# mLSTM score matmuls moved to split float32r keys and queries, with the phase's SBUF layout reordered to hold them

A Trainium2 kernel in raw Bass, reviewed for correctness before it was run.

## The reference

~~~python
import jax, jax.numpy as jnp
from jax import lax
import numpy as np
D_MODEL = 2048
BATCH = 1
SEQ = 512
DEPTH = 1
POOL_WIDTH = D_MODEL // 2
POOL_WINDOWS = (2, 4, 8, 16)
N_POOL_GROUPS = len(POOL_WINDOWS)
POOL_GROUP_DIM = POOL_WIDTH // N_POOL_GROUPS
MLSTM_WIDTH = D_MODEL
MLSTM_HEADS = 8
MLSTM_HEAD_DIM = MLSTM_WIDTH // MLSTM_HEADS
CHUNK = 128
N_EXPERTS = 16
EC_CAPACITY_FACTOR = 2
EXPERT_FF = D_MODEL // 2
N_GATE_COLS = 4 * MLSTM_HEADS
COL_POOL = 0
COL_Q = COL_POOL + POOL_WIDTH
COL_K = COL_Q + MLSTM_WIDTH
COL_V = COL_K + MLSTM_WIDTH
COL_O = COL_V + MLSTM_WIDTH
COL_IF = COL_O + MLSTM_WIDTH
COL_GP = COL_IF + N_GATE_COLS
COL_GM = COL_GP + D_MODEL
N_IN = COL_GM + D_MODEL
DEEPNORM_ALPHA = (2.0 * DEPTH) ** 0.25
DEEPNORM_BETA = (8.0 * DEPTH) ** -0.25
LN_EPS = 1e-5
GN_EPS = 1e-6
kernel_name = "pool_mlstm_ec_moe_deepnorm_encoder"
def layer_norm(x, g, b):
    xf = x.astype(jnp.float32)
    mu = jnp.mean(xf, axis=-1, keepdims=True)
    var = jnp.mean(jnp.square(xf - mu), axis=-1, keepdims=True)
    return ((xf - mu) * lax.rsqrt(var + LN_EPS) * g.astype(jnp.float32) + b.astype(jnp.float32)).astype(x.dtype)
def pool_mixer(u, w_grp, scale):
    bsz, seq, _ = u.shape
    t = jnp.arange(seq)
    ug = u.astype(jnp.float32).reshape(bsz, seq, N_POOL_GROUPS, POOL_GROUP_DIM)
    outs = []
    for grp, win in enumerate(POOL_WINDOWS):
        xg = ug[:, :, grp]
        cs = jnp.concatenate([jnp.zeros((bsz, 1, POOL_GROUP_DIM), jnp.float32),
                              jnp.cumsum(xg, axis=1)], axis=1)
        lo = jnp.clip(t - win // 2, 0, seq)
        hi = jnp.clip(t + win // 2, 0, seq)
        cnt = (hi - lo).astype(jnp.float32)[None, :, None]
        diff = (cs[:, hi] - cs[:, lo]) / cnt - xg
        outs.append(jnp.einsum('bsc,ce->bse', diff.astype(u.dtype), w_grp[grp]))
    return jnp.concatenate(outs, axis=-1) * scale
def mlstm_scan(q, k, v, log_i, log_f):
    bsz, nh, seq, dh = q.shape
    nc = seq // CHUNK
    def chunks(a):
        a = a.reshape((bsz, nh, nc, CHUNK) + a.shape[3:])
        return jnp.moveaxis(a, 2, 0)
    lower_tri = jnp.tril(jnp.ones((CHUNK, CHUNK), dtype=bool))
    def step(carry, xs):
        c_st, n_st, m_st = carry
        qc, kc, vc, ic, fc = xs
        b = jnp.cumsum(fc, axis=-1)
        g = b[..., -1]
        dmat = b[..., :, None] - b[..., None, :] + ic[..., None, :]
        dmat = jnp.where(lower_tri, dmat, -jnp.inf)
        inter = b + m_st[..., None]
        m_t = jnp.maximum(inter, jnp.max(dmat, axis=-1))
        a_mat = jnp.einsum('bhtk,bhsk->bhts', qc, kc) * jnp.exp(dmat - m_t[..., None])
        w_inter = jnp.exp(inter - m_t)
        num = (jnp.einsum('bhts,bhsv->bhtv', a_mat, vc)
               + w_inter[..., None] * jnp.einsum('bhvk,bhtk->bhtv', c_st, qc))
        den = jnp.sum(a_mat, axis=-1) + w_inter * jnp.einsum('bhk,bhtk->bht', n_st, qc)
        h = num / jnp.maximum(jnp.abs(den), jnp.exp(-m_t))[..., None]
        a_log = g[..., None] - b + ic
        m_new = jnp.maximum(g + m_st, jnp.max(a_log, axis=-1))
        decay = jnp.exp(g + m_st - m_new)
        wa = jnp.exp(a_log - m_new[..., None])
        c_new = decay[..., None, None] * c_st + jnp.einsum('bhsv,bhsk->bhvk', vc * wa[..., None], kc)
        n_new = decay[..., None] * n_st + jnp.einsum('bhs,bhsk->bhk', wa, kc)
        return (c_new, n_new, m_new), h
    carry0 = (jnp.zeros((bsz, nh, dh, dh), jnp.float32),
              jnp.zeros((bsz, nh, dh), jnp.float32),
              jnp.zeros((bsz, nh), jnp.float32))
    _, hs = lax.scan(step, carry0, (chunks(q), chunks(k), chunks(v), chunks(log_i), chunks(log_f)))
    return jnp.moveaxis(hs, 0, 2).reshape(bsz, nh, seq, dh)
def mlstm_mixer(q, k, v, o, gate_pre, b_if, norm_w):
    bsz, seq, _ = q.shape
    def heads(a):
        return a.astype(jnp.float32).reshape(bsz, seq, MLSTM_HEADS, MLSTM_HEAD_DIM).transpose(0, 2, 1, 3)
    qh = heads(q) * (MLSTM_HEAD_DIM ** -0.5)
    kh = heads(k)
    vh = heads(v)
    gts = (gate_pre.astype(jnp.float32) + b_if.astype(jnp.float32)).transpose(0, 2, 1)
    i_f, f_f, i_b, f_b = jnp.split(gts, 4, axis=1)
    h_fwd = mlstm_scan(qh, kh, vh, i_f, jax.nn.log_sigmoid(f_f))
    flip = lambda a: jnp.flip(a, axis=2)
    h_bwd = flip(mlstm_scan(flip(qh), flip(kh), flip(vh), flip(i_b), flip(jax.nn.log_sigmoid(f_b))))
    h = h_fwd + h_bwd
    mu = jnp.mean(h, axis=-1, keepdims=True)
    var = jnp.mean(jnp.square(h - mu), axis=-1, keepdims=True)
    hn = ((h - mu) * lax.rsqrt(var + GN_EPS)).transpose(0, 2, 1, 3).reshape(bsz, seq, MLSTM_WIDTH)
    hn = hn * norm_w.astype(jnp.float32)
    return (jax.nn.sigmoid(o.astype(jnp.float32)) * hn).astype(q.dtype)
def expert_choice_moe(x, w_router, w_gate, w_up, w_down):
    bsz, seq, dm = x.shape
    cap = EC_CAPACITY_FACTOR * seq // N_EXPERTS
    aff = jax.nn.softmax((x @ w_router).astype(jnp.float32), axis=-1)
    gate, idx = lax.top_k(aff.transpose(0, 2, 1), cap)
    xe = jax.vmap(lambda xb, ib: xb[ib])(x, idx)
    hid = (jax.nn.silu(jnp.einsum('becd,edf->becf', xe, w_gate))
           * jnp.einsum('becd,edf->becf', xe, w_up))
    y = jnp.einsum('becf,efd->becd', hid, w_down) * gate[..., None].astype(x.dtype)
    return jax.vmap(lambda ib, yb: jnp.zeros((seq, dm), y.dtype)
                    .at[ib.reshape(-1)].add(yb.reshape(-1, dm)))(idx, y)
def setup_inputs(seed: int = 0) -> dict:
    key = jax.random.key(seed)
    ks = jax.random.split(key, 20)
    f32 = jnp.float32
    nrm = lambda k, shape, s: jax.random.normal(k, shape, f32) * s
    x = jax.random.normal(ks[0], (BATCH, SEQ, D_MODEL), f32)
    w_in = nrm(ks[1], (DEPTH, D_MODEL, N_IN), D_MODEL ** -0.5)
    i_bias = nrm(ks[2], (DEPTH, MLSTM_HEADS), 0.1)
    f_bias = jnp.linspace(3.0, 6.0, MLSTM_HEADS, dtype=f32)[None, :] + nrm(ks[3], (DEPTH, MLSTM_HEADS), 0.1)
    i_bias_b = nrm(ks[4], (DEPTH, MLSTM_HEADS), 0.1)
    f_bias_b = jnp.linspace(3.0, 6.0, MLSTM_HEADS, dtype=f32)[None, :] + nrm(ks[5], (DEPTH, MLSTM_HEADS), 0.1)
    b_if = jnp.concatenate([i_bias, f_bias, i_bias_b, f_bias_b], axis=-1)
    w_pool_grp = nrm(ks[6], (DEPTH, N_POOL_GROUPS, POOL_GROUP_DIM, POOL_GROUP_DIM), POOL_GROUP_DIM ** -0.5)
    pool_scale = 1.0 + nrm(ks[7], (DEPTH, POOL_WIDTH), 0.1)
    w_pool_up = nrm(ks[8], (DEPTH, POOL_WIDTH, D_MODEL), POOL_WIDTH ** -0.5)
    mlstm_norm_w = 1.0 + nrm(ks[9], (DEPTH, MLSTM_WIDTH), 0.02)
    w_mlstm_up = nrm(ks[10], (DEPTH, MLSTM_WIDTH, D_MODEL), MLSTM_WIDTH ** -0.5)
    w_out = nrm(ks[11], (DEPTH, D_MODEL, D_MODEL), D_MODEL ** -0.5 * DEEPNORM_BETA)
    ln1_g = 1.0 + nrm(ks[12], (DEPTH, D_MODEL), 0.02)
    ln1_b = nrm(ks[13], (DEPTH, D_MODEL), 0.02)
    w_router = nrm(ks[14], (DEPTH, D_MODEL, N_EXPERTS), D_MODEL ** -0.5)
    w_gate = nrm(ks[15], (DEPTH, N_EXPERTS, D_MODEL, EXPERT_FF), D_MODEL ** -0.5)
    w_up = nrm(ks[16], (DEPTH, N_EXPERTS, D_MODEL, EXPERT_FF), D_MODEL ** -0.5)
    w_down = nrm(ks[17], (DEPTH, N_EXPERTS, EXPERT_FF, D_MODEL), EXPERT_FF ** -0.5 * DEEPNORM_BETA)
    ln2_g = 1.0 + nrm(ks[18], (DEPTH, D_MODEL), 0.02)
    ln2_b = nrm(ks[19], (DEPTH, D_MODEL), 0.02)
    return {"x": x, "w_in": w_in, "b_if": b_if, "w_pool_grp": w_pool_grp, "pool_scale": pool_scale,
            "w_pool_up": w_pool_up, "mlstm_norm_w": mlstm_norm_w, "w_mlstm_up": w_mlstm_up,
            "w_out": w_out, "ln1_g": ln1_g, "ln1_b": ln1_b, "w_router": w_router,
            "w_gate": w_gate, "w_up": w_up, "w_down": w_down, "ln2_g": ln2_g, "ln2_b": ln2_b}
def reference(x, w_in, b_if, w_pool_grp, pool_scale, w_pool_up, mlstm_norm_w, w_mlstm_up,
              w_out, ln1_g, ln1_b, w_router, w_gate, w_up, w_down, ln2_g, ln2_b):
    for layer in range(DEPTH):
        wl = w_in[layer]
        proj = lambda lo, hi: x @ wl[:, lo:hi]
        pool_in = proj(COL_POOL, COL_Q)
        q = proj(COL_Q, COL_K)
        k = proj(COL_K, COL_V)
        v = proj(COL_V, COL_O)
        o = proj(COL_O, COL_IF)
        gate_pre = proj(COL_IF, COL_GP)
        gp = jax.nn.sigmoid(proj(COL_GP, COL_GM))
        gm = jax.nn.sigmoid(proj(COL_GM, N_IN))
        y_pool = pool_mixer(pool_in, w_pool_grp[layer], pool_scale[layer]) @ w_pool_up[layer]
        y_mlstm = mlstm_mixer(q, k, v, o, gate_pre, b_if[layer], mlstm_norm_w[layer]) @ w_mlstm_up[layer]
        mix = (gp * y_pool + gm * y_mlstm) @ w_out[layer]
        x = layer_norm(DEEPNORM_ALPHA * x + mix, ln1_g[layer], ln1_b[layer])
        ffn = expert_choice_moe(x, w_router[layer], w_gate[layer], w_up[layer], w_down[layer])
        x = layer_norm(DEEPNORM_ALPHA * x + ffn, ln2_g[layer], ln2_b[layer])
    return x
_drawn_inputs = setup_inputs
def setup_inputs(seed=0):
    import zlib
    import numpy as np
    out = dict(_drawn_inputs(seed))
    spreads = {}
    factors = {'mlstm_norm_w': 8.0, 'ln1_g': 2.69, 'ln1_b': 2.706, 'ln2_g': 2.84, 'ln2_b': 2.912}
    for name, (base, spread) in spreads.items():
        noise = np.random.default_rng([zlib.crc32(name.encode()), seed]).standard_normal(out[name].shape)
        drawn = base * np.exp(spread * noise) if base else spread * noise
        out[name] = __import__('jax').numpy.asarray(drawn.astype(out[name].dtype))
    for name, factor in factors.items():
        out[name] = (out[name] * factor).astype(out[name].dtype)
    return out
~~~

## The kernel before

This version passed the check below.

Parts that the change does not touch are left out, as marked.

~~~python
from contextlib import ExitStack
import concourse.bass as bass
from concourse import mybir
from concourse.alu_op_type import AluOpType as ALU
F32 = mybir.dt.float32
F32R = mybir.dt.float32r
U32 = mybir.dt.uint32
ACT = mybir.ActivationFunctionType
AX = mybir.AxisListType
P = 128
S = 512
D = 2048
TT = S // P
KT = D // P
CW = 512
SK = 4
NCH = D // CW
PW = D // 2
WINDOWS = (2, 4, 8, 16)
GD = PW // len(WINDOWS)
PAD = max(WINDOWS) // 2
HEADS = 8
HD = D // HEADS
PAIRS = HEADS // 2
NE = 16
CAP = 2 * S // NE
FF = D // 2
FT = FF // P
EP = NE // 2
COL_Q = PW
COL_K = COL_Q + D
COL_V = COL_K + D
COL_O = COL_V + D
COL_IF = COL_O + D
NG = 4 * HEADS
COL_GP = COL_IF + NG
COL_GM = COL_GP + D
ALPHA = 2.0 ** 0.25
LN_EPS = 1e-5
GN_EPS = 1e-6
NEG = -1e30
RAW = 4
HL = 2
RAW_M = 8
HL_M = 3
AHEAD_M = HL_M - 1
G_POOL = 0
G_A = G_POOL + 2 * 4
G_B = G_A + NCH * (4 + 2)
G_C = G_B + PAIRS * 5 * 4
G_D = G_C + NCH * 4
G_END = G_D + NCH * 4
U_POOL = 0
U_A = 2
U_B = U_A + 2 * NCH
U_C = U_B + 5 * PAIRS
U_D = U_C + NCH
F_OFF = [0, 512, 896, 1152]
B_OFF = [0, 128, 384, 768]
TRI = 1280
# ... lines 61 to 77 left out
def build(nc, io):
    (x, w_in, b_if, w_pool_grp, pool_scale, w_pool_up, mlstm_norm_w, w_mlstm_up, w_out, ln1_g, ln1_b,
     w_router, w_gate, w_up, w_down, ln2_g, ln2_b, out) = io
    def dram(name, shape):
        return nc.dram_tensor(name, shape, F32, kind="Internal").ap()
# ... lines 83 to 98 left out
    def on(stack, name, shape, dt=F32):
        return stack.enter_context(nc.sbuf_tensor(name, [P, *shape], dt))
# ... lines 101 to 130 left out
    wif_lo = on(sub, "wif_lo", [KT, NG], F32R)
    sub.close()
    g_ones = on(sub, "g_ones", [S])
    g_f = on(sub, "g_f", [2, S])
# ... lines 135 to 138 left out
    gate_pre, gate_log = g_neg[0:NG, 0, :], g_neg[0:NG, 1, :]
    sub.close()
    pmhi = on(sub, "pmhi", [PW // P, S], F32R)
    pmlo_a = on(sub, "pmlo_a", [PW // P // 2, S], F32R)
    late = ExitStack()
    grp_raw = on(late, "grp_raw", [2, 4 * GD])
    late.close()
    pmlo_b = on(sub, "pmlo_b", [PW // P // 2, S], F32R)
    late = ExitStack()
    dhi = on(late, "dhi", [4, S], F32R)
    dlo = on(late, "dlo", [4, S], F32R)
    pool_u = on(late, "pool_u", [4, S + 2 * PAD])
    sum_a = on(late, "sum_a", [2, S + 2 * PAD])
    sum_b = on(late, "sum_b", [2, S + 2 * PAD])
    redge = on(late, "redge", [len(WINDOWS), 2 * PAD])
    grp_hi = on(late, "grp_hi", [4 * GD], F32R)
    grp_lo = on(late, "grp_lo", [4 * GD], F32R)
    late.close()
    sgp = on(late, "sgp", [4, S])
    zt = on(late, "zt", [4, S])
    late.close()
    sub.close()
    kT = on(sub, "kT", [4, S])
    qT = on(sub, "qT", [4, S])
    vv = on(sub, "vv", [TT, 2, HD + 1])
    so = on(sub, "so", [4, S])
    amat = [on(sub, f"amat{h}", [2, TRI]) for h in range(2)]
    gb = on(sub, "gb", [2, S])
    gd = on(sub, "gd", [2, S])
    hh = [on(sub, f"hh{h}", [TT, HD]) for h in range(2)]
    sgm = on(sub, "sgm", [4, S])
    sub.close()
    part.close()
    hghi = on(part, "hghi", [KT, S], F32R)
    hglo = on(part, "hglo", [KT, S], F32R)
    hraw = on(sub, "hraw", [NCH, 4, S])
    sub.close()
    zhi = on(sub, "zhi", [KT, S], F32R)
    zlo = on(sub, "zlo", [KT, S], F32R)
    late = ExitStack()
    cz = on(late, "cz", [2, 2, S])
    late.close()
    xc = on(late, "xc", [TT, CW])
    late.close()
    sub.close()
    part.close()
    acc = on(part, "acc", [TT, D])
    raw_new = [on(part, f"raw{n}", [SK * CW]) for n in range(RAW, RAW + 2)]
    lng1 = on(sub, "lng1", [D])
    lnb1 = on(sub, "lnb1", [D])
    sub.close()
    whi_m = [on(part, "whi2", [SK, CW], F32R)] + whi
    wlo_m = [on(part, "wlo2", [SK, CW], F32R)] + wlo
# ... lines 192 to 206 left out
    r_ones = on(sub, "r_ones", [S])
    sub.close()
    xe = on(part, "xe", [D])
    xeT = on(late, "xeT", [KT, 2, P], F32R)
    late.close()
    lng2 = on(part, "lng2", [D])
    lnb2 = on(part, "lnb2", [D])
    gu = on(late, "gu", [2, FF])
    late.close()
    yhi1 = on(part, "yhi1", [2, CW], F32R)
    ylo1 = on(part, "ylo1", [2, CW], F32R)
# ... lines 218 to 225 left out
    ylo = [on(part, "ylo0", [2, CW], F32R), ylo1]
    part.close()
    def pmlo(k):
        half = PW // P // 2
        return (pmlo_a if k < half else pmlo_b)[:, k % half, :]
    ps = keep.enter_context(nc.psum_tensor("ps", [P, 8, CW], F32))
    U = [ps[:, n, :] for n in range(4)]
    X = [ps[:, 4 + n, :] for n in range(4)]
    Xall = ps[:, 4:8, :]
    def sem(name):
        return keep.enter_context(nc.semaphore(name))
    raw_in = [sem(f"raw_in{n}") for n in range(RAW)]
    raw_in_m = [sem(f"raw_in_m{n}") for n in range(RAW_M)]
    hi_done = sem("hi_done")
    lo_done = sem("lo_done")
    sub_done = sem("sub_done")
    unit_out = sem("unit_out")
    consts = sem("consts")
    x_in = [sem(f"x_in{n}") for n in range(NCH)]
    wif_in, par_in = sem("wif_in"), sem("par_in")
    id_rdy = sem("id_rdy")
    xT_ps, xT_hi, xT_lo = sem("xT_ps"), sem("xT_hi"), sem("xT_lo")
    wif_h, wif_l = sem("wif_h"), sem("wif_l")
    gate_ps, pre_rdy, soft_rdy, gate_rdy = sem("gate_ps"), sem("pre_rdy"), sem("soft_rdy"), sem("gate_rdy")
    rows_ps, neg_rdy, m_rdy, em_rdy = sem("rows_ps"), sem("neg_rdy"), sem("m_rdy"), sem("em_rdy")
    neg_st, col_ps, col_rdy = sem("neg_st"), sem("col_ps"), sem("col_rdy")
    grp_in, grph, grpl, grp_ps = sem("grp_in"), sem("grph"), sem("grpl"), sem("grp_ps")
    diff_rdy, dhi_rdy, dlo_rdy = sem("diff_rdy"), sem("dhi_rdy"), sem("dlo_rdy")
    pm_hi, pm_lo = sem("pm_hi"), sem("pm_lo")
    zp_st = sem("zp_st")
    zt_free, so_free, sgm_free = sem("zt_free"), sem("so_free"), sem("sgm_free")
    v_ones = sem("v_ones")
    gb_in, gd_rdy, e_rdy, s_ps, a_rdy = sem("gb_in"), sem("gd_rdy"), sem("e_rdy"), sem("s_ps"), sem("a_rdy")
    av_ps, den_abs, rec_rdy, hf_rdy = sem("av_ps"), sem("den_abs"), sem("rec_rdy"), sem("hf_rdy")
    var_rdy, sq_rdy, hn_rdy = sem("var_rdy"), sem("sq_rdy"), sem("hn_rdy")
    ht_ps, hg_rdy, hg_st, sgm_st = sem("ht_ps"), sem("hg_rdy"), sem("hg_st"), sem("sgm_st")
    hraw_in = [sem(f"hraw_in{n}") for n in range(NCH)]
    hgs_hi, hgs_lo = sem("hgs_hi"), sem("hgs_lo")
    cz_in = [sem(f"cz_in{n}") for n in range(2)]
    z_rdy, z_hi, z_lo = sem("z_rdy"), sem("z_hi"), sem("z_lo")
    xc_in = sem("xc_in")
    dve, act, pool = sem("dve"), sem("act"), sem("pool")
    var1_rdy, sq1_rdy, x1_rdy, x1_st = sem("var1_rdy"), sem("sq1_rdy"), sem("x1_rdy"), sem("x1_st")
    ln_in, ln2_in = sem("ln_in"), sem("ln2_in")
    wr_in, x1T_ps, x1T_rdy = sem("wr_in"), sem("x1T_ps"), sem("x1T_rdy")
    lg_ps, lgT_rdy, lg_max, lg_exp, aff_rdy = (sem("lg_ps"), sem("lgT_rdy"), sem("lg_max"), sem("lg_exp"),
                                               sem("aff_rdy"))
    affT_ps, slot_rdy, slotT_ps, acc_scaled = sem("affT_ps"), sem("slot_rdy"), sem("slotT_ps"), sem("acc_scaled")
    oh_rdy, tok_ps, tok_cp, tok_rdy = sem("oh_rdy"), sem("tok_ps"), sem("tok_cp"), sem("tok_rdy")
    xe_in, xeT_ps, xeT_hi, xeT_lo = sem("xe_in"), sem("xeT_ps"), sem("xeT_hi"), sem("xeT_lo")
    scat_ps, scat_rdy, gw_ps, gw_rdy = sem("scat_ps"), sem("scat_rdy"), sem("gw_ps"), sem("gw_rdy")
    slots_free = sem("slots_free")
    gu_rdy, guT_ps, sig_rdy, silu_rdy, hid_pre = (sem("gu_rdy"), sem("guT_ps"), sem("sig_rdy"), sem("silu_rdy"),
# ... lines 279 to 281 left out
    o_var, o_sq, o_rdy, out_st = sem("o_var"), sem("o_sq"), sem("o_rdy"), sem("out_st")
    ahead = [zt_free, so_free, sgm_free, hg_rdy, hid_lo, y_lo, comb_ps, acc_add]
    class Spare:
        def __init__(self, eng):
# ... lines 286 to 292 left out
    def _(sp):
# ... lines 294 to 319 left out
        def expert_load(i, k, src):
            sp.wait_ge(lo_done, i * 48 + (G_END + k - RAW_M + 1))
            if k == 2:
                sp.wait_ge(sub_done, 4 * G_END)
            sp.dma_start(raw_m[k % RAW_M][:, :].rearrange("p (k n) -> p k n", k=SK),
                         src.rearrange("p e k n -> p (e k) n")).then_inc(raw_in_m[k % RAW_M], 16)
        sp.wait_ge(sub_done, 4 * G_D)
        with sp.Fori(0, EP) as i:
            for e in range(2):
# ... lines 329 to 343 left out
    def _(pl):
# ... lines 345 to 396 left out
        with pl.Fori(0, NCH) as i:
            pl.wait_ge(unit_out, 8 * i + (4 * U_A + 8))
            pl.dma_start(zp_v[:, bass.ds(4 * i, 4), :], zt[:, :, :]).then_inc(zp_st, 16)
            stored(zp_st, i, zt_free)
        pl.wait_ge(sub_done, 4 * G_B)
        pl.wait_ge(neg_st, 16)
        pl.wait_ge(zp_st, 16 * NCH)
        pl.memset(vv[:, :, :, HD:HD + 1], 1.0).then_inc(v_ones, 1)
        def decay_rows(i, h):
            src = gate_rows_d[:, bass.ds(2 * i + h, 1), :].rearrange("d h s -> h d s")
# ... lines 407 to 415 left out
        with pl.Fori(0, PAIRS - 1) as i:
# ... lines 417 to 419 left out
            store_heads(i)
            pl.wait_ge(unit_out, 20 * i + (4 * U_B + 20))
            spare.take_wait()
            pl.dma_start(sgm_v[:, bass.ds(4 * i, 4), :], sgm[:, :, :]).then_inc(sgm_st, 16)
            stored(hg_st, i, so_free)
            stored(sgm_st, i, sgm_free)
# ... lines 426 to 433 left out
        pl.dma_start(hraw[:, i, :, :], hg_v[:, 4 * i:4 * i + 4, :]).then_inc(hraw_in[i], 16)
        pl.wait_ge(unit_out, 4 * (U_B + 5 * PAIRS))
        pl.dma_start(sgm_v[:, 4 * i:4 * i + 4, :], sgm[:, :, :]).then_inc(sgm_st, 16)
        pl.wait_ge(sgm_st, 16 * PAIRS)
        def load_cz(i, s):
# ... lines 439 to 450 left out
        with pl.Fori(0, NCH) as i:
            pl.wait_ge(unit_out, 4 * i + 4 * U_D)
            pl.dma_start(xc[:, :, :], x_v[:, :, bass.ds(i * CW, CW)]).then_inc(xc_in, 16)
        pl.dma_start(lng1[:, :], ln1_g[0:1, :].to_broadcast((P, D))).then_inc(ln_in, 16)
        pl.dma_start(lnb1[:, :], ln1_b[0:1, :].to_broadcast((P, D))).then_inc(ln_in, 16)
        pl.wait_ge(sub_done, 4 * G_END)
        pl.dma_start(wr[:, :, :], tiles_of_rows(w_router[0])).then_inc(wr_in, 16)
        for t in range(TT):
# ... lines 459 to 477 left out
    def _(pe):
# ... lines 479 to 500 left out
        def stage(base, i, per, k, s, n_stages, natural, mhi, mlo, unit):
            pe.wait_ge(lo_done, i * per + (base + k + 1))
            for sub_ in range(4):
                if s == 0 and (per or unit):
                    pe.wait_ge(unit_out, unit * 4 - 3 + sub_)
                cols = slice(sub_ * P, (sub_ + 1) * P)
                for r in range(SK):
# ... lines 508 to 515 left out
                    else:
                        mm(U[sub_], wh[:, cols], ah, start=first, stop=False)
                        mm(U[sub_], wh[:, cols], al, start=False, stop=False)
                        last_ = mm(U[sub_], wl[:, cols], ah, start=False, stop=stop)
                last_.then_inc(sub_done, 1)
        def row_tile(a):
            return lambda kt: a[:, kt, :]
        X_IN = (row_tile(xhi), row_tile(xlo))
        PM_IN = (row_tile(pmhi), pmlo)
        def pool_groups(j):
            pe.wait_ge(dlo_rdy, 2 * j + 2)
            pe.wait_ge(grpl, j + 1)
            for gg in range(2):
                for es in range(2):
                    n = 2 * gg + es
                    for ct in range(2):
                        w = slice((gg * 2 + ct) * GD + es * P, (gg * 2 + ct) * GD + (es + 1) * P)
                        a = 2 * gg + ct
                        mm(X[n], grp_hi[:, w], dhi[:, a, :], start=ct == 0, stop=False)
                        mm(X[n], grp_hi[:, w], dlo[:, a, :], start=False, stop=False)
                        last_ = mm(X[n], grp_lo[:, w], dhi[:, a, :], start=False, stop=ct == 1)
                    last_.then_inc(grp_ps, 1)
        for s in range(4):
            stage(G_POOL, 0, 0, s, s, 4, False, *X_IN, 0)
            if s == 0:
                gates()
        pe.wait_ge(gate_rdy, 1)
        for k in range(4):
            last = mm(X[k][0:HEADS, :], ident[0:NG, HEADS * k:HEADS * (k + 1)], gate_log if k % 2 else gate_pre,
                      start=True, stop=True)
        last.then_inc(rows_ps, 1)
        for s in range(4):
# ... lines 548 to 555 left out
            if s == 3:
                pe.wait_ge(col_rdy, 2)
                pool_groups(0)
            stage(G_POOL, 0, 0, 4 + s, s, 4, False, *X_IN, 1)
        def two_chunks(i, first):
            for j in range(2):
                for s in range(4):
                    if first and j == 0 and s == 2:
                        pe.wait_ge(pm_lo, 4)
                        pool_groups(1)
                    stage(G_A, i, 12, 6 * j + s, s, 4, False, *X_IN, 4 * i + (U_A + 2 * j))
                if first and j == 0:
                    pe.wait_ge(pm_lo, PW // P)
                for s in range(2):
                    stage(G_A, i, 12, 6 * j + 4 + s, s, 2, False, *PM_IN, 4 * i + (U_A + 2 * j + 1))
        two_chunks(0, True)
        with pe.Fori(1, NCH // 2) as i:
            two_chunks(i, False)
        def scores(h):
            for kt in range(TT):
                for c in range(2):
                    last_ = mm(X[kt], kT[:, 2 * h + c, kt * P:(kt + 1) * P], qT[:, 2 * h + c, :],
                               start=c == 0, stop=c == 1)
                last_.then_inc(s_ps, 1)
        def values(h, d):
            for qt in range(TT):
                keys = range(qt + 1) if d == 0 else range(qt, TT)
                for kt in keys:
                    at = (F_OFF[kt] + (qt - kt) * P) if d == 0 else (B_OFF[kt] + qt * P)
                    last_ = mm(X[qt][:, 0:HD + 1], amat[h][:, d, at:at + P], vv[:, kt, h, :],
                               start=kt == keys[0], stop=kt == keys[-1])
                last_.then_inc(av_ps, 1)
        def head_back(h):
            for c in range(2):
                for t in range(TT):
                    last_ = transpose(X[c][:, t * P:(t + 1) * P], hh[h][:, t, c * P:(c + 1) * P])
                last_.then_inc(ht_ps, 1)
        with pe.Fori(0, PAIRS) as i:
            for k in range(20):
                if k == 9:
                    pe.wait_ge(unit_out, 20 * i + 4 * (U_B + 2))
                    pe.wait_ge(hg_rdy, 4 * i + 1)
                    scores(0)
                if k == 11:
                    pe.wait_ge(a_rdy, 16 * i + 8)
                    scores(1)
                if k == 13:
                    pe.wait_ge(a_rdy, 16 * i + 16)
                    pe.wait_ge(unit_out, 20 * i + 4 * (U_B + 3))
                    pe.wait_ge(v_ones, 1)
                    values(0, 0)
                if k == 14:
# ... lines 608 to 618 left out
                if k == 18:
                    pe.wait_ge(hg_rdy, 4 * i + 2 + 1)
                    head_back(1)
                stage(G_B, i, 20, k, k % 4, 4, k // 4 == 2, *X_IN, 5 * i + (U_B + k // 4))
        with pe.Fori(0, NCH) as i:
            for s in range(4):
# ... lines 625 to 630 left out
        pe.wait_ge(consts, 5)
        pe.wait_ge(unit_out, 4 * (U_D + NCH))
        pe.wait_ge(wr_in, 16)
        def x1_across(t):
# ... lines 635 to 701 left out
        def combine(c):
            for t in range(TT):
# ... lines 704 to 707 left out
                last_.then_inc(comb_ps, 1)
        def steps(q, first, end, last_pair=False):
            for k in range(first, end):
                if k == 2:
# ... lines 712 to 778 left out
    def _(sc):
        A = nc.scalar.activation
        order = Order(sc, act)
        def split(base, i, per, k):
            n = base + k
            sc.wait_ge(raw_in[k % RAW], i * (16 * (per // RAW)) + 16 * (n // RAW + 1))
            if n >= HL:
                sc.wait_ge(sub_done, i * (4 * per) + 4 * (n - HL + 1))
            A(whi[k % HL][:, :, :].rearrange("p k n -> p (k n)"), raw[k % RAW][:, :], ACT.Copy).then_inc(hi_done, 1)
        def read_out(base, i, per, k, dst, func):
            for sub_ in range(4):
                sc.wait_ge(sub_done, i * (4 * per) + (4 * (base + k) + sub_ + 1))
                A(dst(sub_), U[sub_], func).then_inc(unit_out, 1)
        for kt in range(KT):
            sc.wait_ge(xT_ps, kt + 1)
            A(xhi[:, kt, :], ps[:, kt % 8, :], ACT.Copy).then_inc(xT_hi, 1)
        split(G_POOL, 0, 0, 0)
        sc.wait_ge(wif_in, 16)
        A(wif_hi[:, :, :], wif[:, :, :], ACT.Copy).then_inc(wif_h, 1)
        def log_sigmoids():
            sc.wait_ge(gate_ps, 1)
# ... lines 800 to 807 left out
        def group_weights(j):
            sc.wait_ge(grp_in, 16)
            if j:
                sc.wait_ge(grp_ps, 4)
            A(grp_hi[:, :], grp_raw[:, j, :], ACT.Copy).then_inc(grph, 1)
        def differences(j, gg):
            sc.wait_ge(diff_rdy, 2 * j + gg + 1)
            if j:
                sc.wait_ge(grp_ps, 4)
            src = (sum_a if gg == 0 else sum_b)[:, :, PAD:PAD + S]
            A(dhi[:, 2 * gg:2 * gg + 2, :], src, ACT.Copy).then_inc(dhi_rdy, 1)
        def groups_out(j):
            for n in range(4):
                sc.wait_ge(grp_ps, 4 * j + n + 1)
                A(pmhi[:, 4 * j + n, :], X[n], ACT.Copy, scale=ps_col[:, 4 * j + n:4 * j + n + 1]).then_inc(pm_hi, 1)
        for k in range(8):
            split(G_POOL, 0, 0, k + 1)
            if k == 1:
                log_sigmoids()
            if k == 3:
                read_out(G_POOL, 0, 0, k, lambda n: pool_u[:, n, PAD:PAD + S], ACT.Copy)
            if k == 4:
                sc.wait_ge(m_rdy, 1)
                A(g_em[0:HEADS, :, :], g_m[0:HEADS, :, :], ACT.Exp, scale=-1.0).then_inc(em_rdy, 1)
                group_weights(0)
            if k == 5:
                differences(0, 0)
                differences(0, 1)
            if k == 7:
                sc.wait_ge(neg_st, 16)
                groups_out(0)
                group_weights(1)
                sc.wait_ge(dlo_rdy, 2)
                read_out(G_POOL, 0, 0, k, lambda n: pool_u[:, n, PAD:PAD + S], ACT.Copy)
        def two_chunks(i, first):
            for k in range(12):
                split(G_A, i, 12, k + 1)
                if first and k < 2:
                    differences(1, k)
                if first and k == 2:
                    groups_out(1)
                if k % 6 == 3:
                    read_out(G_A, i, 12, k, lambda n: sgp[:, n, :], ACT.Sigmoid)
        two_chunks(0, True)
        with sc.Fori(1, NCH // 2) as i:
            two_chunks(i, False)
        def decays(i, h):
            sc.wait_ge(gd_rdy, 4 * i + 2 * h + 2)
            for kt in range(TT):
                for d in range(2):
                    bias = a_col[:, bass.ds(2 * i + h, 1), d, kt:kt + 1].rearrange("p a b -> p (a b)")
                    own = slice(kt * P, (kt + 1) * P)
                    off = F_OFF[kt] if d == 0 else B_OFF[kt]
                    here = off if d == 0 else off + kt * P
                    A(amat[h][:, d, here:here + P], gd[:, d, own], ACT.Exp, bias=bias).then_inc(e_rdy, 1)
                    rest = slice((kt + 1) * P, S) if d == 0 else slice(0, kt * P)
                    n = rest.stop - rest.start
                    if n:
                        there = off + P if d == 0 else off
                        A(amat[h][:, d, there:there + n], gb[:, d, rest], ACT.Exp, bias=bias).then_inc(e_rdy, 1)
        def denominator(i, h, d):
            sc.wait_ge(av_ps, 16 * i + 8 * h + 4 * d + 4)
            A(den[:, d, :], Xall[:, :, HD], ACT.Abs).then_inc(den_abs, 1)
        def forward_out(i, h):
            sc.wait_ge(rec_rdy, 4 * i + 2 * h + 1)
            for t in range(TT):
                A(hh[h][:, t, :], X[t][:, 0:HD], ACT.Copy, scale=den[:, 0, t:t + 1]).then_inc(hf_rdy, 1)
        def head_root(i, h):
            sc.wait_ge(var_rdy, 2 * i + h + 1)
            A(rstd[:, :], mv[:, :, 1], ACT.Sqrt, bias=geps[:, 0:1]).then_inc(sq_rdy, 1)
        with sc.Fori(0, PAIRS) as i:
            for k in range(20):
                split(G_B, i, 20, k + 1)
                if k == 3:
                    sc.wait_ge(v_ones, 1)
                    read_out(G_B, i, 20, k, lambda n: kT[:, n, :], ACT.Copy)
                if k == 7:
                    read_out(G_B, i, 20, k, lambda n: qT[:, n, :], ACT.Copy)
                if k == 8:
                    decays(i, 0)
                if k == 10:
                    decays(i, 1)
                if k == 11:
                    read_out(G_B, i, 20, k, lambda n: vv[:, n, :, 0:HD], ACT.Copy)
                if k == 13:
                    denominator(i, 0, 0)
                    forward_out(i, 0)
                if k == 14:
                    denominator(i, 0, 1)
                    head_root(i, 0)
                if k == 15:
                    denominator(i, 1, 0)
                    forward_out(i, 1)
                    sc.wait_ge(so_free, i + 1)
                    read_out(G_B, i, 20, k, lambda n: so[:, n, :], ACT.Sigmoid)
                if k == 16:
                    denominator(i, 1, 1)
                    head_root(i, 1)
                if k == 19:
                    sc.wait_ge(sgm_free, i + 1)
                    read_out(G_B, i, 20, k, lambda n: sgm[:, n, :], ACT.Sigmoid)
        for c in range(NCH):
            sc.wait_ge(hraw_in[c], 16)
            A(hghi[:, 4 * c:4 * c + 4, :], hraw[:, c, :, :], ACT.Copy).then_inc(hgs_hi, 1)
        def z_parts(i):
            for n in range(4):
                sc.wait_ge(z_rdy, 4 * i + n + 1)
                A(zhi[:, bass.ds(4 * i + n, 1), :], cz[:, n % 2, 1:2, :], ACT.Copy).then_inc(z_hi, 1)
        with sc.Fori(0, NCH) as i:
            for k in range(4):
                split(G_C, i, 4, k + 1)
                if k == 3:
                    z_parts(i)
        with sc.Fori(0, NCH - 1) as i:
            for k in range(4):
                split(G_D, i, 4, k + 1)
        for k in range(3):
            split(G_D + 4 * (NCH - 1), 0, 0, k + 1)
        sc.wait_ge(var1_rdy, 1)
        A(rstd[:, :], mv[:, :, 1], ACT.Sqrt, bias=leps[:, 0:1]).then_inc(sq1_rdy, 1)
        def logits_out(t):
            sc.wait_ge(lg_ps, t + 1)
            A(lgT[0:NE, t * P:(t + 1) * P], ps[0:NE, 4 * (t % 2), 0:P], ACT.Copy).then_inc(lgT_rdy, 1)
        for t in range(TT):
            for b in range(4):
                sc.wait_ge(x1T_ps, 4 * t + b + 1)
                A(x1T[t % 2][:, 4 * b:4 * b + 4, :], ps[:, 4 * (t % 2) + b, :], ACT.Copy).then_inc(x1T_rdy, 1)
            if t:
                logits_out(t - 1)
# ... lines 937 to 940 left out
        for t in range(TT):
            A(acc[:, t, :], acc[:, t, :], ACT.Copy, scale=ALPHA).then_inc(acc_scaled, 1)
        def split_m(q, k):
            sc.wait_ge(raw_in_m[k % RAW_M], q * (16 * 48 // RAW_M) + 16 * (k // RAW_M + 1))
            sc.wait_ge(slots_free, 48 * q + (k + 1))
            A(whi_m[k % HL_M][:, :, :].rearrange("p k n -> p (k n)"), raw_m[k % RAW_M][:, :], ACT.Copy)\
                .then_inc(hi_done, 1)
        def tokens_hi(q):
            for b in range(4):
                sc.wait_ge(xeT_ps, 4 * q + b + 1)
                A(xeT[:, 4 * b:4 * b + 4, :, 0:CAP], X[b].rearrange("p (r e n) -> p r e n", r=4, e=2), ACT.Copy)\
                    .then_inc(xeT_hi, 1)
        def hidden(q, e):
# ... lines 954 to 956 left out
            sc.wait_ge(hid_pre, 2 * q + e + 1)
            A(hid[e][:, :, 0:CAP], hid_tmp[:, :].rearrange("p (f n) -> p f n", f=FT), ACT.Copy).then_inc(hid_hi, 1)
        def steps(q, first, end, last_pair=False):
            for k in range(first, end):
                if k + AHEAD_M < 48:
# ... lines 962 to 964 left out
                if k == 2:
                    for e in range(2):
                        sc.wait_ge(scat_ps, 2 * q + e + 1)
                        A(scat[:, e, :], X[e], ACT.Copy).then_inc(scat_rdy, 1)
                if k < 32 and k % 4 == 3:
                    c = k % 16 // 4
                    sc.wait_ge(slots_free, 48 * q + (k + 1 + HL_M))
                    A(gu[:, c // 2, c % 2 * CW:(c % 2 + 1) * CW], U[c], ACT.Copy).then_inc(gu_rdy, 1)
                if k == 17:
                    hidden(q, 0)
                if k == 33:
                    hidden(q, 1)
                if k >= 32 and k % 2 == 1:
# ... lines 978 to 980 left out
                    if c >= 2:
                        sc.wait_ge(comb_ps, 16 * q + 4 * (c - 1) + 1)
                    A(yhi[c % 2][:, e, :], U[2 * e + c % 2], ACT.Copy, scale=gate_w[:, e:e + 1]).then_inc(y_hi, 1)
                if k == 34 and not last_pair:
                    tokens_hi(q + 1)
# ... lines 986 to 996 left out
    def _(ve):
        V = nc.vector
        order = Order(ve, dve)
        def less(o, a, hi):
            return V.tensor_tensor(o, a, hi.bitcast(F32), ALU.subtract)
        def split(base, i, per, k):
# ... lines 1003 to 1007 left out
        for kt in range(KT):
            ve.wait_ge(xT_hi, kt + 1)
            less(xlo[:, kt, :], ps[:, kt % 8, :], xhi[:, kt, :]).then_inc(xT_lo, 1)
        split(G_POOL, 0, 0, 0)
        ve.wait_ge(wif_h, 1)
        less(wif_lo[:, :, :], wif[:, :, :], wif_hi[:, :, :]).then_inc(wif_l, 1)
        def log_sigmoids():
            ve.wait_ge(soft_rdy, 1)
# ... lines 1016 to 1041 left out
        def group_weights(j):
            ve.wait_ge(grph, j + 1)
            less(grp_lo[:, :], grp_raw[:, j, :], grp_hi[:, :]).then_inc(grpl, 1)
        def differences(j, gg):
            ve.wait_ge(unit_out, 4 * j + 4)
            ve.wait_ge(consts, 5)
            w, win = 2 * j + gg, WINDOWS[2 * j + gg]
# ... lines 1049 to 1072 left out
            ve.wait_ge(dhi_rdy, w + 1)
            less(dlo[:, 2 * gg:2 * gg + 2, :], src[:, :, PAD:PAD + S], dhi[:, 2 * gg:2 * gg + 2, :])\
                .then_inc(dlo_rdy, 1)
            ve.wait_ge(dlo_rdy, w + 1)
# ... lines 1077 to 1094 left out
            if k == 7:
                groups_out(0)
                group_weights(1)
        def two_chunks(i, first):
            for k in range(12):
                split(G_A, i, 12, k + 1)
                if first and k < 2:
                    differences(1, k)
                if first and k == 2:
                    groups_out(1)
                if k % 6 == 5:
                    j = k // 6
                    ve.wait_ge(zt_free, 2 * i + j + 1)
                    for n in range(4):
                        ve.wait_ge(sub_done, 48 * i + (4 * (G_A + k) + n + 1))
                        if n == 0:
                            ve.wait_ge(unit_out, 16 * i + 4 * (U_A + 2 * j + 1))
                        V.tensor_tensor(zt[:, n, :], U[n], sgp[:, n, :], ALU.mult).then_inc(unit_out, 1)
        two_chunks(0, True)
        with ve.Fori(1, NCH // 2) as i:
            two_chunks(i, False)
        def decayed_scores(i, h):
            ve.wait_ge(e_rdy, 28 * i + 14 * h + 14)
            for kt in range(TT):
                ve.wait_ge(s_ps, 8 * i + 4 * h + kt + 1)
                for d, off, (at, n) in ((0, F_OFF[kt], f_range(kt)), (1, B_OFF[kt], b_range(kt))):
                    a = amat[h][:, d, off:off + n]
                    V.scalar_tensor_tensor(a, X[kt][:, at:at + n], HD ** -0.5, a, ALU.mult, ALU.mult)\
                        .then_inc(a_rdy, 1)
        def reciprocals(i, h, d):
            em = em_col[:, bass.ds(2 * i + h, 1), d, :].rearrange("p a t -> p (a t)")
            ve.wait_ge(den_abs, 4 * i + 2 * h + d + 1)
            order.add(V.tensor_tensor(den[:, d, :], den[:, d, :], em, ALU.max))
            order.wait()
            V.reciprocal(den[:, d, :], den[:, d, :]).then_inc(rec_rdy, 1)
        def backward_and_norm(i, h):
            reciprocals(i, h, 1)
            ve.wait_ge(rec_rdy, 4 * i + 2 * h + 2)
            ve.wait_ge(hf_rdy, 8 * i + 4 * h + 4)
            for t in range(TT):
                o = hh[h][:, t, :]
                order.add(V.scalar_tensor_tensor(o, X[t][:, 0:HD], den[:, 1, t:t + 1], o, ALU.mult, ALU.add))
            order.wait()
# ... lines 1138 to 1142 left out
                last_ = V.bn_aggr(mv[:, t, :], stat[:, t, 0, :])
                if t < TT - 1:
                    order.add(last_)
            last_.then_inc(var_rdy, 1)
            order.wait()
            ve.wait_ge(sq_rdy, 2 * i + h + 1)
            order.add(V.reciprocal(rstd[:, :], rstd[:, :]))
            order.wait()
            for t in range(TT):
                V.tensor_scalar(hh[h][:, t, :], hh[h][:, t, :], mv[:, t, 0:1], rstd[:, t:t + 1], ALU.subtract,
                                ALU.mult).then_inc(hn_rdy, 1)
        def gated_head(i, h):
            for c in range(2):
                n = 2 * h + c
                ve.wait_ge(ht_ps, 4 * i + n + 1)
                nw = nw_col[:, bass.ds(4 * i + n, 1)]
                V.scalar_tensor_tensor(so[:, n, :], X[c], nw, so[:, n, :], ALU.mult, ALU.mult).then_inc(hg_rdy, 1)
        with ve.Fori(0, PAIRS) as i:
            order.loop(i, 30)
            for k in range(20):
                split(G_B, i, 20, k + 1)
                if k == 9:
                    decayed_scores(i, 0)
                if k == 11:
                    decayed_scores(i, 1)
                if k == 13:
                    reciprocals(i, 0, 0)
                if k == 14:
                    backward_and_norm(i, 0)
                if k == 15:
                    ve.wait_ge(hf_rdy, 8 * i + 4)
                    reciprocals(i, 1, 0)
                if k == 16:
                    ve.wait_ge(hn_rdy, 8 * i + 4)
                    backward_and_norm(i, 1)
                if k == 17:
                    ve.wait_ge(unit_out, 20 * i + 4 * (U_B + 4))
                    gated_head(i, 0)
                if k == 18:
                    gated_head(i, 1)
            order.end(PAIRS)
        for c in range(NCH):
            ve.wait_ge(hgs_hi, c + 1)
            less(hglo[:, 4 * c:4 * c + 4, :], hraw[:, c, :, :], hghi[:, 4 * c:4 * c + 4, :]).then_inc(hgs_lo, 1)
        with ve.Fori(0, NCH) as i:
            order.loop(i, 0)
            for k in range(4):
                split(G_C, i, 4, k + 1)
                if k == 3:
                    for n in range(4):
                        ve.wait_ge(cz_in[n % 2], 64 * i + 32 * (n // 2) + 32)
                        ve.wait_ge(sub_done, 16 * i + (4 * (G_C + k) + n + 1))
                        V.tensor_tensor(cz[:, n % 2, 0, :], U[n], cz[:, n % 2, 0, :], ALU.mult)\
                            .then_inc(unit_out, 1)
                        ve.wait_ge(unit_out, 4 * i + (4 * U_C + n + 1))
                        V.tensor_tensor(cz[:, n % 2, 1, :], cz[:, n % 2, 0, :], cz[:, n % 2, 1, :], ALU.add)\
                            .then_inc(z_rdy, 1)
                        ve.wait_ge(z_hi, 4 * i + n + 1)
                        row = bass.ds(4 * i + n, 1)
                        less(zlo[:, row, :], cz[:, n % 2, 1:2, :], zhi[:, row, :]).then_inc(z_lo, 1)
            order.end(NCH)
        def residual(i):
            ve.wait_ge(xc_in, 16 * i + 16)
            for t in range(TT):
                ve.wait_ge(sub_done, 16 * i + (4 * (G_D + 3) + t + 1))
                o = acc[:, t, bass.ds(i * CW, CW)]
                V.scalar_tensor_tensor(o, xc[:, t, :], ALPHA, U[t], ALU.mult, ALU.add).then_inc(unit_out, 1)
            for t in range(TT):
                ve.wait_ge(unit_out, 4 * i + (4 * U_D + t + 1))
                order.add(V.bn_stats(stat[:, t, bass.ds(i, 1), :].rearrange("p a b -> p (a b)"),
                                     acc[:, t, bass.ds(i * CW, CW)]))
# ... lines 1214 to 1307 left out
        def split_m(q, k):
            ve.wait_ge(hi_done, 48 * q + (G_END + k + 1))
            less(wlo_m[k % HL_M][:, :, :].rearrange("p k n -> p (k n)"), raw_m[k % RAW_M][:, :],
                 whi_m[k % HL_M][:, :, :].rearrange("p k n -> p (k n)")).then_inc(lo_done, 1)
        def steps(q, first, end, last_pair=False):
            for k in range(first, end):
                if k + AHEAD_M < 48:
# ... lines 1315 to 1355 left out
_INS = ["x", "w_in", "b_if", "w_pool_grp", "pool_scale", "w_pool_up", "mlstm_norm_w", "w_mlstm_up", "w_out",
        "ln1_g", "ln1_b", "w_router", "w_gate", "w_up", "w_down", "ln2_g", "ln2_b"]
def kernel(**inputs):
# ... lines 1359 to 1363 left out
    for name in _INS:
        a = np.ascontiguousarray(inputs[name])
        arrays[f"in_{name}"] = a
        args.append(nc.dram_tensor(f"in_{name}", a.shape, mybir.dt.from_np(a.dtype), kind="ExternalInput").ap())
    args.append(nc.dram_tensor("out_x", (1, S, D), F32, kind="ExternalOutput").ap())
# ... lines 1369 to 1372 left out
~~~

## The change

The key and query projections are kept as a float32r high part plus a float32r remainder, as x in the kernel already is in `xhi` and `xlo`. The scores then take three float32r matmuls per contraction tile instead of a plain fp32 one. ScalarE copies the high part out of PSUM and VectorE subtracts it to form the low part. To use no more SBUF than before, the high parts share addresses with the gate buffers `sgm` and `so`, which are filled only after the scores are finished.

~~~diff
--- before.py
+++ after.py
@@ -157,17 +157,20 @@
     sgp = on(late, "sgp", [4, S])
     zt = on(late, "zt", [4, S])
     late.close()
     sub.close()
-    kT = on(sub, "kT", [4, S])
-    qT = on(sub, "qT", [4, S])
     vv = on(sub, "vv", [TT, 2, HD + 1])
+    amat = [on(sub, f"amat{h}", [2, TRI]) for h in range(2)]
+    k_lo = on(sub, "k_lo", [4, S], F32R)
+    q_lo = on(sub, "q_lo", [4, S], F32R)
+    k_hi = on(late, "k_hi", [4, S], F32R)
+    q_hi = on(late, "q_hi", [4, S], F32R)
+    late.close()
+    sgm = on(sub, "sgm", [4, S])
     so = on(sub, "so", [4, S])
-    amat = [on(sub, f"amat{h}", [2, TRI]) for h in range(2)]
     gb = on(sub, "gb", [2, S])
     gd = on(sub, "gd", [2, S])
     hh = [on(sub, f"hh{h}", [TT, HD]) for h in range(2)]
-    sgm = on(sub, "sgm", [4, S])
     sub.close()
     part.close()
     hghi = on(part, "hghi", [KT, S], F32R)
     hglo = on(part, "hglo", [KT, S], F32R)
@@ -253,9 +256,9 @@
     diff_rdy, dhi_rdy, dlo_rdy = sem("diff_rdy"), sem("dhi_rdy"), sem("dlo_rdy")
     pm_hi, pm_lo = sem("pm_hi"), sem("pm_lo")
     zp_st = sem("zp_st")
     zt_free, so_free, sgm_free = sem("zt_free"), sem("so_free"), sem("sgm_free")
-    v_ones = sem("v_ones")
+    v_ones, kq_hi = sem("v_ones"), sem("kq_hi")
     gb_in, gd_rdy, e_rdy, s_ps, a_rdy = sem("gb_in"), sem("gd_rdy"), sem("e_rdy"), sem("s_ps"), sem("a_rdy")
     av_ps, den_abs, rec_rdy, hf_rdy = sem("av_ps"), sem("den_abs"), sem("rec_rdy"), sem("hf_rdy")
     var_rdy, sq_rdy, hn_rdy = sem("var_rdy"), sem("sq_rdy"), sem("hn_rdy")
     ht_ps, hg_rdy, hg_st, sgm_st = sem("ht_ps"), sem("hg_rdy"), sem("hg_st"), sem("sgm_st")
@@ -573,10 +576,12 @@
             two_chunks(i, False)
         def scores(h):
             for kt in range(TT):
                 for c in range(2):
-                    last_ = mm(X[kt], kT[:, 2 * h + c, kt * P:(kt + 1) * P], qT[:, 2 * h + c, :],
-                               start=c == 0, stop=c == 1)
+                    n, keys = 2 * h + c, slice(kt * P, (kt + 1) * P)
+                    mm(X[kt], k_hi[:, n, keys], q_hi[:, n, :], start=c == 0, stop=False)
+                    mm(X[kt], k_hi[:, n, keys], q_lo[:, n, :], start=False, stop=False)
+                    last_ = mm(X[kt], k_lo[:, n, keys], q_hi[:, n, :], start=False, stop=c == 1)
                 last_.then_inc(s_ps, 1)
         def values(h, d):
             for qt in range(TT):
                 keys = range(qt + 1) if d == 0 else range(qt, TT)
@@ -850,8 +855,12 @@
                     read_out(G_A, i, 12, k, lambda n: sgp[:, n, :], ACT.Sigmoid)
         two_chunks(0, True)
         with sc.Fori(1, NCH // 2) as i:
             two_chunks(i, False)
+        def keys_or_queries(i, k, hi):
+            for n in range(4):
+                sc.wait_ge(sub_done, 80 * i + (4 * (G_B + k) + n + 1))
+                A(hi[:, n, :], U[n], ACT.Copy).then_inc(kq_hi, 1)
         def decays(i, h):
             sc.wait_ge(gd_rdy, 4 * i + 2 * h + 2)
             for kt in range(TT):
                 for d in range(2):
@@ -879,11 +888,13 @@
             for k in range(20):
                 split(G_B, i, 20, k + 1)
                 if k == 3:
                     sc.wait_ge(v_ones, 1)
-                    read_out(G_B, i, 20, k, lambda n: kT[:, n, :], ACT.Copy)
+                    sc.wait_ge(sgm_free, i + 1)
+                    keys_or_queries(i, k, k_hi)
                 if k == 7:
-                    read_out(G_B, i, 20, k, lambda n: qT[:, n, :], ACT.Copy)
+                    sc.wait_ge(so_free, i + 1)
+                    keys_or_queries(i, k, q_hi)
                 if k == 8:
                     decays(i, 0)
                 if k == 10:
                     decays(i, 1)
@@ -897,15 +908,13 @@
                     head_root(i, 0)
                 if k == 15:
                     denominator(i, 1, 0)
                     forward_out(i, 1)
-                    sc.wait_ge(so_free, i + 1)
                     read_out(G_B, i, 20, k, lambda n: so[:, n, :], ACT.Sigmoid)
                 if k == 16:
                     denominator(i, 1, 1)
                     head_root(i, 1)
                 if k == 19:
-                    sc.wait_ge(sgm_free, i + 1)
                     read_out(G_B, i, 20, k, lambda n: sgm[:, n, :], ACT.Sigmoid)
         for c in range(NCH):
             sc.wait_ge(hraw_in[c], 16)
             A(hghi[:, 4 * c:4 * c + 4, :], hraw[:, c, :, :], ACT.Copy).then_inc(hgs_hi, 1)
@@ -1112,8 +1121,12 @@
                         V.tensor_tensor(zt[:, n, :], U[n], sgp[:, n, :], ALU.mult).then_inc(unit_out, 1)
         two_chunks(0, True)
         with ve.Fori(1, NCH // 2) as i:
             two_chunks(i, False)
+        def keys_or_queries(i, k, hi, lo):
+            for n in range(4):
+                ve.wait_ge(kq_hi, 8 * i + (k - 3 + n + 1))
+                less(lo[:, n, :], U[n], hi[:, n, :]).then_inc(unit_out, 1)
         def decayed_scores(i, h):
             ve.wait_ge(e_rdy, 28 * i + 14 * h + 14)
             for kt in range(TT):
                 ve.wait_ge(s_ps, 8 * i + 4 * h + kt + 1)
@@ -1160,8 +1173,12 @@
         with ve.Fori(0, PAIRS) as i:
             order.loop(i, 30)
             for k in range(20):
                 split(G_B, i, 20, k + 1)
+                if k == 3:
+                    keys_or_queries(i, k, k_hi, k_lo)
+                if k == 7:
+                    keys_or_queries(i, k, q_hi, q_lo)
                 if k == 9:
                     decayed_scores(i, 0)
                 if k == 11:
                     decayed_scores(i, 1)
~~~

## The check

The check is the build for the chip, then a run in the instruction-level simulator with its race detector on. The run must end, and the outputs must be finite and agree with the reference within bounds. The ways it can end:

A. it passes
B. a data race: two accesses to the same memory (SBUF, PSUM or DRAM) that nothing orders, a PSUM bank conflict among them
C. a semaphore race: a wait that different increments can meet, or an increment or clear that is not ordered with a wait and can change what the wait sees
D. deadlock or hang: instructions wait on each other for ever, whether the build finds the cycle, the simulator stops, or the run times out
E. NaN or inf turns up in an output or on the way
F. wrong values: finite, but they differ from the reference by more than the check allows
G. a read of memory that was never written or still holds another tile's data, or an access out of bounds
H. the build refuses the kernel: no space, an operand or instruction that the hardware rules do not allow, or a check of the builder such as low-precision accumulation
I. the chip stops the program with an error

## The review, before the run

**Shared addresses `k_hi`/`sgm` and `q_hi`/`so` (highest risk).** `k_hi` and `q_hi` go on `late`, which is closed before `sgm` and `so` go on `sub`. So `sgm` lands on `k_hi` and `so` on `q_hi`.

- Within a trip, ScalarE writes `k_hi` at k=3 and `q_hi` at k=7. PE reads both in `scores(0)` before stage 9 and in `scores(1)` before stage 11.
- `so` is written at k=15 and `sgm` at k=19. Each write follows a `sub_done` wait for that same stage, and PE signals it after `scores(1)`.
- VectorE's reads of the high parts end in `unit_out` increments, which PE waits for before the next unit.
- Across trips, `sc.wait_ge(sgm_free, i + 1)` now precedes the `k_hi` write, and `sc.wait_ge(so_free, i + 1)` precedes the `q_hi` write. The pairing matches the addresses.

**Deadlock from the earlier waits.** Both free semaphores are in `ahead`, so trip 0 should pass at 1. Trip i needs i stores. The pool loop makes them at the end of trip i-1, after `unit_out` reaches `20 * i + (4 * U_B + 20)` for that trip. All of that is work from trip i-1. The last trip needs 4, which is 1 plus the three trips of `Fori(0, PAIRS - 1)`.

ScalarE issues `split` for stage 4 before it blocks at k=3. That split needs stages 0 to 2 only, so PE can finish stage 3.

**Semaphore counts.**
- `kq_hi` rises by 8 per trip, from ScalarE only. VectorE waits for `8 * i + (k - 3 + n + 1)`: 1 to 4 at k=3 and 5 to 8 at k=7.
- `unit_out` still rises by 20 per trip. The k and q units now come from VectorE.
- ScalarE's next increments (v) need `sub_done` of stage 11. PE reaches that only after the stage 8 waits have seen all of q. The two engines' increments therefore cannot mix.
- `order.loop(i, 30)` stays right, because the new subtractions do not use `order.add`.

**PSUM.** ScalarE reads `U[n]`, then VectorE reads it after `kq_hi`, then PE overwrites it after `unit_out`. ScalarE may be on `U[n+1]` meanwhile, which is another bank. In `scores`, each `X[kt]` holds one group: start on the first of six matmuls, stop on the sixth.

**Layout.** Offsets from the base of `sub`, in bytes:
- `vv` 0–8224, `amat` to 28704, `k_lo` to 36896, `q_lo` to 45088
- `k_hi`/`sgm` to 53280, `q_hi`/`so` to 61472
- `gb`, `gd` and `hh` to 77856

The old layout also ended at 77856, so the space needed is unchanged.

**Earlier tenants.** `k_lo` and `q_lo` cover `pmlo_b`, `sgp` and part of `zt`. The high parts cover the rest of `zt`, `pool_u` and `sum_a`. Pool sets `v_ones` only after `sub_done` reaches `4 * G_B` and all `zp_st` stores have landed. ScalarE waits for `v_ones` before its first copy, and VectorE inherits that through `kq_hi`. `gb` and `gd` move over `sum_b`, `redge` and `grp_hi`, whose reads precede the same pool wait.

**Later tenants.** Assuming `part` held just `xhi` and `xlo`, `hraw` covers 0–32768: `vv`, `amat` and the head of `k_lo`. The new order keeps the live `sgm` and `so` out of it. `zlo` does cover `sgm`, but `cz` loads only after `sgm_st` is complete.

**Least trusted place.** The omitted pool lines load the first `hraw` chunks in the last pair. If they wait for all values or later, `vv` and `amat` are dead. If chunks 0 and 1 went out on `s_ps` alone, which sufficed for the old `kT` and `qT`, they would now hit live `vv` and `amat`. The reordering suggests that the author considered this overlap.

**Operands and numerics.** `less(lo[:, n, :], U[n], hi[:, n, :])` has one PSUM and one SBUF input, the same form as for `xlo`. The Trainium skill's PSUM page allows VectorE one PSUM tensor input. Float32r pairs of 128 by 512 already run in `pool_groups`. The dropped low-by-low term matches the other projections. A top-k flip is possible but unlikely.

**Chances:** A 82%, B 8%, C 1%, D 3%, E 1%, F 2%, G 1%, H 2%, I 0%.

Forecast: A

## The result

The version passed the check.

## Why

**High parts under the gate buffers.** `k_hi` and `q_hi` are placed on `late` and freed before `sgm` and `so` are placed on `sub`. By the sizes shown, `sgm` has the bytes of `k_hi` (45088 to 53280 from the base of `sub`), and `so` has those of `q_hi` (53280 to 61472).

Inside a trip the order comes from PE. It issues `scores(0)` before stage 9 and `scores(1)` before stage 11. ScalarE fills `so` and `sgm` only after `sub_done` of stages 15 and 19, so every read of the high parts is finished.

Across trips the order comes from the moved waits. `sc.wait_ge(sgm_free, i + 1)` now stands before the `k_hi` copies, and `sc.wait_ge(so_free, i + 1)` before the `q_hi` copies. Left at k=19 and k=15, they would have let trip 1 overwrite bytes that trip 0's stores could still be reading. Exchanging the two waits would have left the k=3 copy without a guard for `sgm`.

**No cycle from the earlier waits.** Trip i needs the stores of trip i-1. Pool calls `store_heads(i)` before `pl.wait_ge(unit_out, 20 * i + (4 * U_B + 20))`, and after that wait it issues the `sgm` store and calls `stored` for both free semaphores. Earlier work alone satisfies that wait. Before ScalarE blocks at k=3 it has issued the splits up to stage 4, so PE can complete stage 3. The last trip needs 4 from each free semaphore: three stores from `pl.Fori(0, PAIRS - 1)`, and a first credit that the `ahead` list suggests.

**PSUM readers.** ScalarE and VectorE now both read `U[n]`. The Trainium skill's PSUM page says that two engines on one bank and quadrant at once collide, reads included. `ve.wait_ge(kq_hi, 8 * i + (k - 3 + n + 1))` makes the second read follow the first. It waits for 1 to 4 at k=3 and 5 to 8 at k=7, and `kq_hi` rises by 8 per trip. A wait one too low could have put both engines on one bank and let VectorE read a high part not yet written.

**Release of the unit.** `unit_out` now comes from VectorE's subtraction, the last reader of `U[n]`. It still rises by 20 per trip, so the waits of PE and Pool keep their meaning. `pe.wait_ge(unit_out, 20 * i + 4 * (U_B + 2))` before `scores(0)` covers both parts: VectorE had itself waited for the high copy. Had ScalarE kept the increment, PE could have overwritten `U[n]` before the subtraction.

**Earlier and later tenants.** The new buffers lie over, among others, `grp_raw`, `pmlo_b`, `dhi`, `sgp`, `dlo`, `zt`, `pool_u` and `sum_a`. Pool raises `v_ones` only after `sub_done` of `4 * G_B` and all `zp_st` stores, and ScalarE waits for it before the first copy. Afterwards, if `part` held just `xhi` and `xlo`, `zlo` covers `sgm` and `so`. VectorE writes it only after `cz_in`, which follows `pl.wait_ge(sgm_st, 16 * PAIRS)`, and after `sub_done` of the `G_C` stages, whose operands are left out but which by the names use the gated heads.

**Numbers.** Each `X[kt]` bank sees six matmuls, with start on the first and stop on the sixth. Of the four products of the parts, only low by low is missing, as in `pool_groups`.

**Not settled.** The loads of `hraw` chunks before the last, the bodies of `stored`, `store_heads` and `Spare`, and the contents of `part` are left out above. The pass shows that no conflict was detected there, not which line prevents it. No run with one of the waits removed is shown, so the slips above are not run. The margin to the error bound is not shown either.

## On a chip

A run on a chip is not shown, so the float32r rounding of keys and queries on silicon, and any effect of it on the expert selection, stay open. The code orders the two reads of each `U[n]` bank through `kq_hi`, which is the ordering that the Trainium skill's PSUM page requires, so no collision is expected there.

## The review in hindsight

The forecast was right. The deciding step was to derive the aliasing from the allocation order and pair each free semaphore with the buffer whose bytes it protects: "The pairing matches the addresses." It then checked that moving those waits earlier could not close a cycle, by showing that trip i depends on stores fed only by trip i-1.

The doubt it kept, over the early `hraw` chunks landing on `vv` and `amat`, was a fair one, since the lines that issue those loads are left out above. The pass answers it without showing how.

The list of earlier tenants was incomplete. It says "The high parts cover the rest of `zt`, `pool_u` and `sum_a`" and omits the tail of `dlo`, which occupied the same offsets as `zt` before it. For the low parts it omits, among others, `grp_raw`, `dhi` and the head of `dlo`, and `gb` also meets the tail of `sum_a`. None of these matters: PE's `pool_groups` has finished with `dhi` and `dlo` before `sub_done` reaches `4 * G_B`, and the same Pool wait covers them all.

The review also put both of Pool's stores after the `unit_out` wait. `store_heads(i)` stands before it, which does not change the argument about the cycle.

## What to carry to other kernels

When a buffer is moved onto the bytes of another, a wait that protects the old owner's reads must stand before the first write of the new tenant. Check that each wait names the semaphore of the bytes it now guards, and that the earlier position asks only for work of an earlier trip. When a second engine becomes the last reader of a PSUM bank, the release must follow that engine's read, and the two engines' reads must be ordered. Lay old and new offsets side by side, including the phases before and after, because a reorder can change any neighbour.
